# A change to a kernel

A Trainium2 kernel in Tile. Each change is traced through the code before it is run; then its result is given, and at the end why.

## The inputs

From the reference program:

~~~python
D_MODEL = 2048
BATCH = 1
SEQ = 256
DEPTH = 1
GRID_W = 64
WIN_H = 8
WIN_W = 16
Q_BLOCK = 128
HEAD_DIM = 128
NA_WIDTH = D_MODEL // 2
NA_HEADS = NA_WIDTH // HEAD_DIM
SSM_WIDTH = D_MODEL // 4
SSM_CH = 16
SSM_GROUPS = SSM_WIDTH // SSM_CH
SSM_STATE = 64
MEM_WIDTH = D_MODEL // 4
MEM_HEADS = 4
MEM_HEAD_DIM = MEM_WIDTH // MEM_HEADS
N_MEM = 256
MIX_WIDTH = NA_WIDTH + SSM_WIDTH + MEM_WIDTH
IN_WIDTH = 3 * NA_WIDTH + SSM_WIDTH + MEM_WIDTH
D_FF = 4 * D_MODEL
EPS = 1e-6
DT_MIN = 1e-3
DT_MAX = 1e-1
LAM_RE_MAX = -1e-4
kernel_name = "hybrid_natten_s5_memory_block"
_first_inputs = setup_inputs
_narrow_inputs = setup_inputs
~~~

The reference program's inputs, by name, type and shape:

~~~text
x: float32 [1, 256, 2048]
mem: float32 [1, 256, 2048]
norm_mix_pre: float32 [1, 2048]
w_in: float32 [1, 2048, 4096]
na_rpb: float32 [1, 8, 15, 31]
ssm_lam_re: float32 [1, 2, 32, 64]
ssm_lam_im: float32 [1, 2, 32, 64]
ssm_log_dt: float32 [1, 2, 32]
ssm_b_re: float32 [1, 2, 32, 64, 16]
ssm_b_im: float32 [1, 2, 32, 64, 16]
ssm_c_re: float32 [1, 2, 32, 16, 64]
ssm_c_im: float32 [1, 2, 32, 16, 64]
ssm_d: float32 [1, 32, 16]
w_glu: float32 [1, 512, 512]
b_glu: float32 [1, 512]
mem_norm: float32 [1, 2048]
w_mem_kv: float32 [1, 2048, 1024]
out_norm_na: float32 [1, 1024]
out_norm_ssm: float32 [1, 512]
out_norm_mem: float32 [1, 512]
w_out: float32 [1, 2048, 2048]
norm_mix_post: float32 [1, 2048]
norm_mlp_pre: float32 [1, 2048]
w_ff1: float32 [1, 2048, 8192]
w_ff2: float32 [1, 8192, 2048]
norm_mlp_post: float32 [1, 2048]
~~~

## The kernel

This version passes the check below.

~~~python
import math
from contextlib import ExitStack
import numpy as np
import concourse.bass as bass
import concourse.tile as tile
from concourse import mybir
from concourse._compat import with_exitstack
from concourse.masks import make_identity
F32 = mybir.dt.float32
F32R = mybir.dt.float32r
I32 = mybir.dt.int32
AF = mybir.ActivationFunctionType
ALU = mybir.AluOpType
AX = mybir.AxisListType
PSUM = bass.MemoryType.PSUM
S = 256
D = 2048
KT = D // 128
DFF = 4 * D
GRID_W = 64
WIN_H = 8
WIN_W = 16
NAH = 8
MEMH = 4
EPS = 1e-6
LAM_RE_MAX = -1e-4
SCALE = 128 ** -0.5
MASKED = -3.0e38
CH = 8
G1 = 14
HALF = DFF // 2 // 128
GLU_AT = 4
V_PRE, V_MEM, V_NA, V_SSM, V_MO, V_POST, V_MLP, V_BGLU, V_D, NV = 0, 16, 32, 40, 44, 48, 64, 80, 84, 88
def plan():
    p = []
    def k_outer(m, cols, rows=KT):
        for k in range(rows):
            p.extend((m, k, c) for c in cols)
    def out_outer(m, cols, ks):
        for c in cols:
            p.extend((m, k, c) for k in ks)
    k_outer("w_in", list(range(24, 28)) + list(range(28, 32)))
    k_outer("w_mem_kv", range(8), KT - 2)
    for cols in (range(4), range(4, 8)):
        for k in range(KT - 2, KT):
            p.extend(("w_mem_kv", k, c) for c in cols)
    for g in range(2):
        k_outer("w_in", range(16 + 4 * g, 20 + 4 * g))
        for h in range(4 * g, 4 * g + 4):
            out_outer("w_in", (h, 8 + h), range(KT))
    out_outer("w_out", range(16), range(12, 16))
    for o in range(0, 16, 2):
        if o == 2 * GLU_AT:
            out_outer("w_glu", range(4), range(4))
        out_outer("w_out", (o, o + 1), range(8))
    out_outer("w_out", range(16), range(8, 12))
    for h in range(2):
        b = HALF * h
        if h == 0:
            k_outer("w_ff1", range(b, b + G1))
            out_outer("w_ff1", range(b + G1, b + HALF), range(KT))
        else:
            out_outer("w_ff1", range(b, b + HALF), range(KT))
        for o in range(4):
            for k in range(b, b + HALF):
                p.extend(("w_ff2", k, c) for c in range(4 * o, 4 * o + 4))
    assert len(p) % CH == 0
    return p
def stream(mats):
    p = plan()
    out = np.empty((len(p) // CH, 128, CH, 128), np.float32)
    flat = {n: w.reshape(w.shape[0] // 128, 128, w.shape[1] // 128, 128) for n, w in mats.items()}
    for i, (m, k, c) in enumerate(p):
        out[i // CH, :, i % CH, :] = flat[m][k, :, c, :]
    return out.reshape(len(p) // CH, 128, CH * 128)
@with_exitstack
def hybrid_kernel(ctx: ExitStack, tc: tile.TileContext, A: dict, out: bass.AP, dbg=None):
    nc = tc.nc
    ctx.enter_context(tc.manual_schedule())
    mult, add, sub = ALU.mult, ALU.add, ALU.subtract
    clk = dict(V=0.0, G=0.0, A=0.0, E=0.0)
    chain = [None, 0.0]
    def book(e, cost):
        t = max(clk[e], clk["E"])
        if chain[0] is not None and chain[0] != e:
            t = max(t, chain[1])
        clk[e] = t + cost
        if chain[0] is not None:
            chain[:] = [e, t + cost + 200.0]
    class Engine:
        def __init__(self, e, raw):
            self.e, self.raw = e, raw
        def __getattr__(self, name):
            f = getattr(self.raw, name)
            e = self.e
            def call(o, *a, **kw):
                n = 1
                for d in o.shape[1:]:
                    n *= d
                if e == "E":
                    m = a[0].shape[-1]
                    if name == "transpose":
                        c = 110.0
                    elif a[0].dtype == F32R:
                        c = n * 0.4225
                    else:
                        c = max(n, 128) * 1.69 * (0.31 if m == 32 else 1.0) if n > 4 else 110.0
                elif name == "tensor_reduce":
                    c = 80 + 1.04 * a[0].shape[1] * a[0].shape[2]
                elif e == "A":
                    c = 175 + 0.76 * n
                elif e == "V":
                    c = (130 if n > 64 else 200) + n * {"tensor_copy": 0.52, "reciprocal": 8.0, "tensor_tensor_scan": 1.1,
                                   "tensor_scalar": 0.7, "memset": 0.3}.get(name, 1.04)
                else:
                    c = 150 + n * {"tensor_scalar": 1.1, "memset": 0.5, "tensor_copy": 1.6}.get(name, 2.25)
                book(e, c)
                return f(o, *a, **kw)
            return call
    V, G, ACT, PE = (Engine(e, r) for e, r in zip("VGAE", (nc.vector, nc.gpsimd, nc.scalar, nc.tensor)))
    const = ctx.enter_context(tc.tile_pool(name="const", bufs=1))
    wpool = ctx.enter_context(tc.tile_pool(name="wpool", bufs=3))
    small = ctx.enter_context(tc.tile_pool(name="small", bufs=4))
    ps = ctx.enter_context(tc.tile_pool(name="ps", bufs=1, space=PSUM))
    def acc():
        return ps.tile([128, 512], F32, name="acc", tag="bank", bufs=6)
    def att():
        return ps.tile([128, 512], F32, name="att", tag="bank", bufs=6)
    def big():
        return ps.tile([128, 1024], F32, name="big", tag="big", bufs=1)
    def tt(eng, o, a, b, op):
        eng.tensor_tensor(o, a, b, op=op)
    def stt(o, a, s, b, op0, op1):
        V.scalar_tensor_tensor(o, a, s, b, op0=op0, op1=op1)
    def ts(o, a, s1, op0, s2=None, op1=None, eng=None):
        if op1 is None:
            (eng or V).tensor_scalar(o, a, s1, None, op0=op0)
        else:
            (eng or V).tensor_scalar(o, a, s1, s2, op0=op0, op1=op1)
    def act(o, i, f=AF.Copy, **kw):
        ACT.activation(o, i, f, **kw)
    def split(h, l, src, g):
        act(h, src, AF.Copy, scale=g)
        stt(l, src, g, h.bitcast(F32), mult, sub)
    BD = const.tile([128, 2, 128], F32, name="BD")
    V.memset(BD, 0.0)
    dummy = small.tile([128, 2], F32, name="dummy", bufs=1)
    act(dummy, BD[:, 0, 0:2], AF.Exp)
    vecs = const.tile([128, NV], F32, name="vecs")
    nc.sync.dma_start(vecs, A["vecs"])
    lam = const.tile([128, 3, 32], F32, name="lam")
    nc.scalar.dma_start(lam, A["lam"])
    def keep_warm(p, n):
        for _ in range(n):
            PE.matmul(p[:, 0:128], BD[:, 0, :], BD[:, 1, :], start=True, stop=True, skip_group_check=True)
    keep_warm(acc(), 18)
    ident = const.tile([128, 128], F32, name="ident")
    make_identity(nc, ident)
    ones = const.tile([128, 2], F32, name="ones")
    G.memset(ones, 1.0)
    mhalf = const.tile([128, 2], F32, name="mhalf")
    G.memset(mhalf, -0.5)
    def col(base, i=0):
        return vecs[:, base + i:base + i + 1]
    tasks = []
    BACK = dict(V=2600.0, G=3000.0, A=2200.0)
    def spawn(gen, pri=1):
        i = sum(1 for t in tasks if t[0] <= pri)
        tasks.insert(i, [pri, gen, clk["E"]])
        return gen
    def live(gen):
        return any(t[1] is gen for t in tasks)
    def step(t):
        chain[:] = ["", clk["E"]]
        try:
            next(t[1])
            t[2] = chain[1]
        except StopIteration:
            tasks[:] = [u for u in tasks if u is not t]
        chain[0] = None
    def tick():
        for t in list(tasks):
            if any(clk[e] - clk["E"] > BACK[e] for e in BACK):
                break
            if t[2] <= clk["E"]:
                step(t)
    def drain(g):
        while live(g):
            for t in list(tasks):
                step(t)
    def wait_for(g):
        while live(g):
            yield
    wsrc = A["w"]
    NCHUNK = wsrc.shape[0]
    AHEAD, PREF = 2, 3
    before_dma, before_conv = {}, {}
    pool_share = [False]
    on_pool = {}
    class W:
        raw = {}
        con = {}
        cur, pos = -1, CH
        nd = nv = 0
    def w_dma(upto):
        while W.nd <= min(upto, NCHUNK - 1):
            c = W.nd
            for f in before_dma.pop(c, ()):
                f()
            W.raw[c] = wpool.tile([128, CH * 128], F32, name="wraw", tag="wraw", bufs=3)
            nc.sync.dma_start(W.raw[c], wsrc[c])
            W.nd += 1
    def w_conv(upto):
        while W.nv <= min(upto, NCHUNK - 1):
            c = W.nv
            w_dma(c)
            for f in before_conv.pop(c, ()):
                f()
            h = wpool.tile([128, CH * 128], F32R, name="wh", tag="wh", bufs=3)
            l = wpool.tile([128, CH * 128], F32R, name="wl", tag="wl", bufs=3)
            r = W.raw.pop(c)
            n = CH * 128
            cuts = [0, 256, n] if c == 0 else [0, n]
            back = {e: clk[e] - clk["E"] for e in "VG"}
            on_pool[c] = False
            for a, b in zip(cuts, cuts[1:]):
                act(h[:, a:b], r[:, a:b])
                tt(G if on_pool[c] else V, l[:, a:b], r[:, a:b], h[:, a:b].bitcast(F32), sub)
            W.con[c] = (h, l)
            W.nv += 1
            w_dma(c + PREF)
    def take(n):
        if W.pos == CH:
            if W.cur >= 0:
                del W.con[W.cur]
            W.cur += 1
            W.pos = 0
            w_conv(W.cur + AHEAD)
            if W.cur > 0:
                tick()
        elif W.pos == CH // 2:
            tick()
        h, l = W.con[W.cur]
        a, b = W.pos * 128, (W.pos + n) * 128
        W.pos += n
        return h[:, a:b], l[:, a:b]
    def mm3(o, wh, wl, xh, xl, start, stop):
        PE.matmul(o, wh, xh, start=start, stop=False, skip_group_check=True)
        PE.matmul(o, wh, xl, start=False, stop=False, skip_group_check=True)
        PE.matmul(o, wl, xh, start=False, stop=stop, skip_group_check=True)
    def mm_tok(o, fh, fl, wh, wl, start, stop):
        PE.matmul(o, fh, wh, start=start, stop=False, skip_group_check=True)
        PE.matmul(o, fh, wl, start=False, stop=False, skip_group_check=True)
        PE.matmul(o, fl, wh, start=False, stop=stop, skip_group_check=True)
    def rms(srcs, inv, name, bank=att, bcast=True, root=None, copy=True):
        p = bank()
        for t in range(2):
            for i, s in enumerate(srcs):
                PE.matmul(p[:, t:t + 1], s[:, t * 128:(t + 1) * 128], ones[:, 0:1], start=(i == 0),
                          stop=(i == len(srcs) - 1), skip_group_check=True)
        v = small.tile([128, 2], F32, name="rv", tag="rv")
        ts(v, p[:, 0:2], inv, mult, EPS, add)
        r = const.tile([128, 2], F32, name="rs_" + name)
        (root or rsqrt)(r, v)
        yield
        if not bcast:
            return r, None
        p = bank()
        for t in range(2):
            PE.matmul(p[:, 256 + t * 128:256 + (t + 1) * 128], r[:, t:t + 1].to_broadcast([128, 128]), ident,
                      start=True, stop=True, skip_group_check=True)
        if not copy:
            return r, p[:, 256:512]
        b = const.tile([128, 256], F32, name="rb_" + name, tag="rb", bufs=3)
        act(b, p[:, 256:512])
        yield
        return r, b
    def run(g):
        while True:
            try:
                next(g)
            except StopIteration as e:
                return e.value
    def rsqrt(r, v):
        h = small.tile([128, 2], I32, name="rh", tag="rh")
        y = small.tile([128, 2], F32, name="ry", tag="ry")
        t = small.tile([128, 2], F32, name="rt", tag="rt")
        ts(h, v.bitcast(I32), 1, ALU.logical_shift_right)
        ts(y.bitcast(I32), h, -1.0, mult, 1597463007.0, add)
        ts(v, v, 0.5, mult)
        for i in range(3):
            tt(V, t, y, y, mult)
            stt(t, t, 1.0 if i < 2 else -1.0, v, mult, mult)
            stt(r if i == 2 else y, t, -1.5 if i < 2 else 1.5, y, add, mult)
    def rsqrt_pool(r, v):
        y = small.tile([128, 2], F32, name="ry", tag="ry")
        t = small.tile([128, 2], F32, name="rt", tag="rt")
        tt(G, y, v, mhalf, ALU.pow)
        tt(V, t, y, y, mult)
        stt(t, t, -0.5, v, mult, mult)
        stt(r, t, 1.5, y, add, mult)
    A1 = ExitStack()
    A2 = ExitStack()
    a1 = A1.enter_context(tc.tile_pool(name="a1", bufs=1, side="left"))
    a2 = A2.enter_context(tc.tile_pool(name="a2", bufs=1, side="right"))
    xH = a1.tile([128, KT, 256], F32R, name="xH", tag="x16", bufs=2)
    xL = a1.tile([128, KT, 256], F32R, name="xL", tag="x16", bufs=2)
    xst, mst = {}, {}
    sums = {}
    def stage_in(store, src, k0, k1):
        q = k0 // 4
        if q not in store:
            store[q] = a1.tile([128, 4, 256], F32, name="xst", tag="xst", bufs=2)
        nc.sync.dma_start(store[q][:, k0 - 4 * q:k1 - 4 * q, :], src[:, k0:k1, :])
    def sumsq(name, src, eng=None, **kw):
        if name not in sums:
            sums[name] = a1.tile([128, 256], F32, name="sum_" + name, tag="sums", bufs=2)
            act(sums[name], src, AF.Square, **kw)
            return
        q = a1.tile([128, 256], F32, name="sq", tag="sq", bufs=2)
        act(q, src, AF.Square, **kw)
        tt(G, sums[name], sums[name], q, add)
    def x_prep(k):
        src = xst[k // 4][:, k % 4, :]
        split(xH[:, k, :], xL[:, k, :], src, col(V_PRE, k))
        sumsq("x", src)
    memS = {}
    def m_prep(k):
        src = mst[k // 4][:, k % 4, :]
        m = a1.tile([128, 2, 256], F32R, name="memS", tag="asb", bufs=4)
        memS[k] = m
        split(m[:, 0, :], m[:, 1, :], src, col(V_MEM, k))
        sumsq("m", src)
    for k0, k1 in ((0, 1), (1, 2), (2, 4), (4, 8), (8, 12), (12, 16)):
        before_dma.setdefault(k0, []).append(lambda k0=k0, k1=k1: stage_in(xst, A["xT"], k0, k1))
    for k0 in range(0, 16, 4):
        before_dma.setdefault(14 + k0, []).append(lambda k0=k0: stage_in(mst, A["memT"], k0, k0 + 4))
    for k in range(KT):
        before_conv.setdefault(k, []).append(lambda k=k: x_prep(k))
        before_conv.setdefault(16 + k, []).append(lambda k=k: m_prep(k))
    n32 = [0]
    def t32(name):
        return const.tile([128, 32], F32, name=name)
    lr, th, r2, lbr, lbi, cfr, cfi = (t32(n) for n in ("lr", "th", "r2", "lbr", "lbi", "cfr", "cfi"))
    pw = const.tile([128, 7, 2, 32], F32, name="pw")
    def s32(name):
        return small.tile([128, 32], F32, name=name, tag=name, bufs=1)
    def exp32(o, x):
        t, n, r, p = s32("et"), s32("en"), s32("er"), s32("ep")
        ni = small.tile([128, 32], I32, name="eni", tag="eni", bufs=1)
        ts(t, x, -87.0, ALU.max, 88.0, ALU.min)
        ts(n, t, 1.4426950408889634, mult, 12582912.0, add)
        ts(n, n, -12582912.0, add)
        stt(r, n, -0.693359375, t, mult, add)
        stt(r, n, 2.12194440054690583e-4, r, mult, add)
        ts(p, r, 1.0 / 5040, mult)
        for c in (1.0 / 720, 1.0 / 120, 1.0 / 24, 1.0 / 6, 0.5, 1.0):
            stt(p, p, c, r, add, mult)
        ts(n, n, 127.0, add, 8388608.0, mult)
        V.tensor_copy(ni, n)
        stt(o, p, 1.0, ni.bitcast(F32), add, mult)
    def lam_task():
        LR, LI, LD = lam[:, 0, :], lam[:, 1, :], lam[:, 2, :]
        dt, mag = s32("dt"), s32("mag")
        exp32(dt, LD)
        yield
        ts(lr, LR, LAM_RE_MAX, ALU.min)
        tt(V, mag, lr, dt, mult)
        exp32(mag, mag)
        yield
        tt(V, th, LI, dt, mult)
        k, r, y, sn, cs = s32("k"), s32("r"), s32("y"), s32("sn"), s32("cs")
        ts(k, th, 2 / math.pi, mult, 12582912.0, add)
        ts(k, k, -12582912.0, add)
        stt(r, k, -1.5703125, th, mult, add)
        stt(r, k, -4.837512969970703125e-4, r, mult, add)
        stt(r, k, -(math.pi / 2 - 1.5703125 - 4.837512969970703125e-4), r, mult, add)
        tt(V, y, r, r, mult)
        sc = [(-1.0) ** i / math.factorial(2 * i + 1) for i in range(6)]
        cc = [(-1.0) ** i / math.factorial(2 * i) for i in range(7)]
        ts(sn, y, sc[5], mult)
        for i in range(4, 0, -1):
            stt(sn, sn, sc[i], y, add, mult)
        tt(V, sn, sn, r, mult)
        tt(V, sn, sn, r, add)
        ts(cs, y, cc[6], mult)
        for i in range(5, 0, -1):
            stt(cs, cs, cc[i], y, add, mult)
        ts(cs, cs, 1.0, add)
        yield
        q, c, s, t = s32("q"), s32("c"), s32("s"), s32("t")
        ts(q, k, 0.25, mult, 12582912.0, add)
        ts(q, q, -12582912.0, add)
        stt(k, q, -4.0, k, mult, add)
        tt(V, q, k, k, mult)
        ts(y, q, 1.0, ALU.is_equal)
        tt(V, k, k, y, mult)
        ts(y, q, 0.0, ALU.is_equal)
        ts(q, q, 4.0, ALU.is_equal)
        tt(V, y, y, q, sub)
        tt(V, c, cs, y, mult)
        tt(V, t, sn, k, mult)
        tt(V, c, c, t, sub)
        tt(V, s, sn, y, mult)
        tt(V, t, cs, k, mult)
        tt(V, s, s, t, add)
        tt(V, lbr, mag, c, mult)
        tt(V, lbi, mag, s, mult)
        tt(V, r2, mag, mag, mult)
        pc, psn = c, s
        for l in range(7):
            a, b = pw[:, l, 0, :], pw[:, l, 1, :]
            tt(V, t, psn, psn, mult)
            tt(V, a, pc, pc, mult)
            tt(V, a, a, t, sub)
            stt(b, pc, 2.0, psn, mult, mult)
            if l == 0:
                tt(V, k, a, a, mult)
                tt(V, t, b, b, mult)
                tt(V, k, k, t, add)
                ts(k, k, -0.5, mult, 1.5, add)
                tt(V, a, a, k, mult)
                tt(V, b, b, k, mult)
            pc, psn = a, b
            if l in (0, 3):
                yield
        yield
        den, a, b = k, s32("ca"), s32("cb")
        li = LI
        tt(V, den, lr, lr, mult)
        tt(V, t, li, li, mult)
        tt(V, den, den, t, add)
        V.reciprocal(den, den)
        ts(r, lbr, -1.0, add)
        tt(V, a, r, lr, mult)
        tt(V, b, lbi, li, mult)
        tt(V, a, a, b, add)
        tt(V, cfr, a, den, mult)
        tt(V, a, lbi, lr, mult)
        tt(V, b, r, li, mult)
        tt(V, a, a, b, sub)
        tt(V, cfi, a, den, mult)
        yield
    def idx(ut, d):
        return slice(ut * 8 + d * 4, ut * 8 + d * 4 + 4)
    bpad, cpad = {}, {}
    def load_b(ut):
        bpad[ut] = a2.tile([128, 2, 2, 4, 32], F32, name="bpad", tag="bpad", bufs=1)
        nc.sync.dma_start(bpad[ut], A["b"][:, ut])
    def load_c(ut):
        cpad[ut] = a2.tile([128, 2, 2, 4, 32], F32, name="cpad", tag="cpad", bufs=1)
        nc.sync.dma_start(cpad[ut], A["c"][:, ut])
    W1, W1T, CC, TAB, HH = {}, {}, {}, {}, {}
    TABOK, units = set(), []
    def bc4(x, d, ut):
        return x[:, idx(ut, d)][:, :, None].to_broadcast([128, 4, 32])
    def prep_b(ut):
        load_b(ut)
        w = W1[ut] = a2.tile([128, 2, 2, 4, 64], F32, name="W1", tag="W1", bufs=1)
        b = bpad[ut]
        for d in range(2):
            ob = w[:, d, :, :, 32:64] if d == 0 else w[:, d, :, :, 0:32]
            ol = w[:, d, :, :, 0:32] if d == 0 else w[:, d, :, :, 32:64]
            t = a2.tile([128, 2, 4, 32], F32, name="pt", tag="pt", bufs=1)
            for (o, s, r_, i_) in ((ob, b[:, d], cfr, cfi), (ol, ob, lbr, lbi)):
                tt(V, t, s, bc4(i_, d, ut)[:, None].to_broadcast([128, 2, 4, 32]), mult)
                tt(V, o, s, bc4(r_, d, ut)[:, None].to_broadcast([128, 2, 4, 32]), mult)
                tt(V, o[:, 0], o[:, 0], t[:, 1], sub)
                tt(V, o[:, 1], o[:, 1], t[:, 0], add)
                yield
        yield
        wt = W1T[ut] = a2.tile([128, 2, 2, 2, 128], F32, name="W1T", tag="W1T", bufs=2)
        for d in range(2):
            p = att()
            for c in range(2):
                for h in range(2):
                    PE.transpose(p[:, (2 * c + h) * 128:(2 * c + h + 1) * 128],
                                 w[:, d, c, 2 * h:2 * h + 2, :].rearrange("p a b -> p (a b)"), ident)
            act(wt[:, d].rearrange("p a b c -> p (a b c)"), p)
            yield
    def prep_c(ut):
        load_c(ut)
        c = cpad[ut]
        cc = CC[ut] = a2.tile([128, 2, 2, 2, 4, 32], F32, name="CC", tag="CC", bufs=1)
        for d in range(2):
            C, L = cc[:, d, 0], cc[:, d, 1]
            G.tensor_copy(C[:, 0], c[:, d, 0])
            ts(C[:, 1], c[:, d, 1], -1.0, mult, 0.0, add, eng=G)
            t = a2.tile([128, 2, 4, 32], F32, name="pt2", tag="pt2", bufs=1)
            tt(G, t, C, bc4(lbi, d, ut)[:, None].to_broadcast([128, 2, 4, 32]), mult)
            tt(G, L, C, bc4(lbr, d, ut)[:, None].to_broadcast([128, 2, 4, 32]), mult)
            tt(G, L[:, 0], L[:, 0], t[:, 1], add)
            tt(G, L[:, 1], L[:, 1], t[:, 0], sub)
            yield
    def k0(ut):
        p = att()
        w, cc = W1[ut], CC[ut]
        for d in range(2):
            for q in range(4):
                b = (32, 64) if d == 0 else (0, 32)
                for c in range(2):
                    PE.matmul(p[32 * q:32 * q + 32, d * 32:d * 32 + 32], w[:, d, c, q, b[0]:b[1]],
                              cc[:, d, 0, c, q, :], start=(c == 0), stop=(c == 1), skip_group_check=True,
                              tile_position=(0, 32 * q))
        for q in range(4):
            r = slice(32 * q, 32 * q + 32)
            act(BD[r, :, r], p[r, 0:64].rearrange("p (a b) -> p a b", a=2))
        stt(BD, ident[:, None, :].to_broadcast([128, 2, 128]), col(V_D, ut), BD, mult, add)
    def table(ut, d):
        T = TAB[ut, d] = a2.tile([128, 2, 4, 128], F32, name="tab", tag="tab", bufs=2)
        t = a2.tile([128, 2, 4, 64], F32, name="tabt", tag="tabt", bufs=1)
        G.memset(T[:, 0, :, 0:1], 1.0)
        G.memset(T[:, 1, :, 0:1], 0.0)
        for l in range(7):
            k = 1 << l
            def p(c):
                return pw[:, l, c, idx(ut, d)][:, None, :, None].to_broadcast([128, 2, 4, k])
            E, O = T[:, :, :, 0:k], T[:, :, :, k:2 * k]
            tt(G, t[:, :, :, 0:k], E, p(1), mult)
            tt(G, O, E, p(0), mult)
            tt(G, O[:, 0], O[:, 0], t[:, 1, :, 0:k], sub)
            tt(G, O[:, 1], O[:, 1], t[:, 0, :, 0:k], add)
            if l in (3, 4, 5):
                yield
        yield
        TABOK.add((ut, d))
    uT = a2.tile([128, 4, 256], F32, name="uT")
    U2 = a2.tile([128, 8, 128], F32, name="U2")
    def unit(ut, d):
        X = big()
        X5 = X.rearrange("p (h c s m) -> p h c s m", h=2, c=2, s=2)
        for c in range(2):
            for q in range(4):
                h = 64 * (q % 2)
                PE.matmul(X5[:, q % 2, c, q // 2, :], W1T[ut][h:h + 64, d, c, q // 2, :], U2[h:h + 64, 2 * ut + q // 2, :],
                          start=True, stop=True, skip_group_check=True)
        T = TAB[ut, d]
        AB = a2.tile([128, 2, 2, 512], F32, name="AB", tag="AB", bufs=2)
        a, b = AB[:, 0], AB[:, 1]
        a4 = a.rearrange("p c (q m) -> p c q m", q=4)
        b4 = b.rearrange("p c (q m) -> p c q m", q=4)
        for c in range(2):
            Xc = X5[:, :, c].rearrange("p h s m -> p s h m")
            tt(V, a4[:, c].rearrange("p (s h) m -> p s h m", s=2), Xc,
               T[:, 0].rearrange("p (s h) m -> p s h m", s=2), mult)
            tt(V, b4[:, c].rearrange("p (s h) m -> p s h m", s=2), Xc,
               T[:, 1].rearrange("p (s h) m -> p s h m", s=2), mult)
        big_free.append(1)
        yield
        tt(V, a[:, 0], a[:, 0], b[:, 1], add if d == 0 else sub)
        tt(V, a[:, 1], a[:, 1], b[:, 0], sub if d == 0 else add)
        for q in range(4):
            i = ut * 8 + d * 4 + q
            for c in range(2):
                z = a[:, c, q * 128:(q + 1) * 128]
                if d:
                    z = z[:, ::-1]
                V.tensor_tensor_scan(z, r2[:, i:i + 1].to_broadcast([128, 128]), z, 0.0, op0=mult, op1=add)
            if q == 0:
                yield
        yield
        Hd = HH[ut, d] = a2.tile([128, 2, 4, 128], F32, name="H", tag="H", bufs=2)
        tt(V, Hd, a4, T[:, 0][:, None].to_broadcast([128, 2, 4, 128]), mult)
        tt(G, b4, a4, T[:, 1][:, None].to_broadcast([128, 2, 4, 128]), mult)
        units.append(1)
        tt(G, Hd[:, 0], Hd[:, 0], b4[:, 1], sub if d == 0 else add)
        tt(G, Hd[:, 1], Hd[:, 1], b4[:, 0], add if d == 0 else sub)
        yield
    yg = a2.tile([128, 4, 256], F32, name="yg")
    yHL = {}
    def ssm_out(ut):
        p = att()
        for i in range(2):
            PE.matmul(p[:, i * 128:(i + 1) * 128], BD[:, i, :], uT[:, ut, i * 128:(i + 1) * 128], start=(i == 0),
                      stop=False, skip_group_check=True)
        for i in range(2):
            for d in range(2):
                lam_c = (d == 0) == (i == 0)
                for c in range(2):
                    for q in range(4):
                        o0, h0, n = (0, 0, 128) if not lam_c else (1, 0, 127) if d == 0 else (0, 1, 127)
                        PE.matmul(p[32 * q:32 * q + 32, i * 128 + o0:i * 128 + o0 + n],
                                  CC[ut][:, d, 1 if lam_c else 0, c, q, :], HH[ut, d][:, c, q, h0:h0 + n],
                                  start=False, stop=(d == 1 and c == 1), skip_group_check=True,
                                  tile_position=(0, 32 * q))
        y = a2.tile([128, 256], F32, name="gy", tag="gy", bufs=1)
        t = a2.tile([128, 256], F32, name="gt", tag="gt", bufs=1)
        act(y, p[:, 0:256])
        act(t, p[:, 0:256], AF.Square)
        h_free.update((2 * ut, 2 * ut + 1))
        yield
        ts(t, t, 0.044715, mult, 1.0, add, eng=G)
        tt(G, t, t, y, mult)
        act(t, t, AF.Tanh, scale=math.sqrt(2.0 / math.pi))
        yield
        stt(yg[:, ut, :], t, 1.0, y, add, mult)
        if dbg:
            dbg(f"y{ut}", y)
        yield
    ssm_done = []
    def tab_task():
        for n in range(8):
            while n - len(units) >= 2:
                yield
            yield from table(n // 2, n % 2)
    prepb, prepc, k0s, unit_end, big_free = set(), set(), set(), set(), []
    def until(f):
        while not f():
            yield
    def prep_task():
        for ut in range(4):
            yield from until(lambda: ut == 0 or ut - 1 in k0s)
            yield from prep_b(ut)
            prepb.add(ut)
    def unit_task(par):
        for n in range(par, 8, 2):
            ut, d = n // 2, n % 2
            yield from until(lambda: ssm_done and ut in prepb and (ut, d) in TABOK and len(big_free) == n
                             and n - len(units) < 2 and (n < 2 or n - 2 in h_free))
            yield from unit(ut, d)
            unit_end.add(n)
    h_free = set()
    def ssm_task():
        for ut in range(4):
            yield from prep_c(ut)
            yield from until(lambda: ut in prepb)
            k0(ut)
            k0s.add(ut)
            yield
            yield from until(lambda: 2 * ut + 1 in unit_end)
            yield from ssm_out(ut)
        yield from ssm_fin()
    def ssm_fin():
        yHL["H"] = a2.tile([128, 4, 256], F32R, name="yH", tag="AB", bufs=2)
        yHL["L"] = a2.tile([128, 4, 256], F32R, name="yL", tag="AB", bufs=2)
        half = const.tile([128, 1], F32, name="half")
        V.memset(half, 0.5)
        for ut in range(4):
            split(yHL["H"][:, ut, :], yHL["L"][:, ut, :], yg[:, ut, :], half)
            yield
    def att_task(qk, vt, bias, hl, name, gcol):
        q, k = qk[:, 0, :], qk[:, 1, :]
        p = att()
        for t in range(2):
            PE.matmul(p[:, t * 256:(t + 1) * 256], q[:, t * 128:(t + 1) * 128], k, start=True, stop=True,
                      skip_group_check=True)
        P = a1.tile([128, 2, 256], F32, name="P", tag="asb", bufs=4)
        Pf = P.rearrange("p a b -> p (a b)")
        if bias is None:
            ts(Pf, p, -SCALE, mult)
        else:
            stt(Pf, p, -SCALE, bias.rearrange("p a b -> p (a b)"), mult, sub)
        mn = small.tile([128, 2], F32, name="mn", tag="mn")
        sm = small.tile([128, 2], F32, name="sm", tag="sm")
        V.tensor_reduce(mn, P, axis=AX.X, op=ALU.min)
        for t in range(2):
            act(P[:, t, :], P[:, t, :], AF.Exp, bias=mn[:, t:t + 1], scale=-1.0, accum_out=sm[:, t:t + 1])
        yield
        V.reciprocal(sm, sm)
        for t in range(2):
            ts(P[:, t, :], P[:, t, :], sm[:, t:t + 1], mult)
        yield
        p = att()
        for kt in range(2):
            for t in range(2):
                PE.transpose(p[:, kt * 256 + t * 128:kt * 256 + (t + 1) * 128], P[:, t, kt * 128:(kt + 1) * 128],
                             ident)
        PT = a1.tile([128, 2, 256], F32, name="PT", tag="asb", bufs=4)
        act(PT.rearrange("p a b -> p (a b)"), p)
        yield
        p = att()
        for kt in range(2):
            PE.matmul(p[:, 0:256], vt[:, kt, :], PT[:, kt, :], start=(kt == 0), stop=(kt == 1),
                      skip_group_check=True)
        if gcol is None:
            act(hl, p[:, 0:256])
        else:
            split(hl[0], hl[1], p[:, 0:256], gcol)
        sumsq(name, p[:, 0:256])
        yield
    def first():
        yield from lam_task()
        spawn(tab_task(), 7)
        spawn(prep_task(), 6)
        spawn(unit_task(0), 4)
        spawn(unit_task(1), 4)
    spawn(first(), 2)
    st = spawn(ssm_task(), 5)
    st_rx = {}
    def rx_task():
        yield
        st_rx["t"], st_rx["b"] = yield from rms([sums["x"]], 1.0 / D, "x", acc)
    pu = big()
    pq = [att(), att()]
    def g0out(o):
        return pu[:, o * 256:(o + 1) * 256] if o < 4 else pq[(o - 4) // 2][:, (o % 2) * 256:(o % 2) * 256 + 256]
    for k in range(KT):
        if k == 14:
            rx = spawn(rx_task(), pri=1)
        for o in range(8):
            wh, wl = take(1)
            mm3(g0out(o), wh, wl, xH[:, k, :], xL[:, k, :], start=(k == 0 and o % 2 == 0), stop=(k == KT - 1))
    qkm = a1.tile([128, MEMH, 2, 256], F32, name="qkm")
    drain(rx)
    def g0_evac():
        b = st_rx["b"]
        tt(V, uT, pu.rearrange("p (a b) -> p a b", a=4), b[:, None, :].to_broadcast([128, 4, 256]), mult)
        for j in range(2):
            tt(V, qkm[:, 2 * j:2 * j + 2, 0, :], pq[j].rearrange("p (a b) -> p a b", a=2),
               b[:, None, :].to_broadcast([128, 2, 256]), mult)
        yield
        for q in range(4):
            for i in range(2):
                o = U2[64 * (q % 2) + 32 * i:64 * (q % 2) + 32 * i + 32, q // 2:8:2, :]
                s = uT[32 * q:32 * q + 32, :, i * 128:(i + 1) * 128]
                if i:
                    act(o, s)
                else:
                    V.tensor_copy(o, s)
            if q == 1:
                yield
        ssm_done.append(1)
        if dbg:
            dbg("uT", uT.rearrange("p a b -> p (a b)"))
        yield
    ge = spawn(g0_evac(), pri=1)
    def rm_task():
        yield
        st_rx["mt"], st_rx["mb"] = yield from rms([sums["m"]], 1.0 / D, "m")
    pk = [acc(), acc()]
    pv = [acc(), acc()]
    def mem_k(k):
        for o in range(4):
            wh, wl = take(1)
            m = memS[k]
            mm3(pk[o // 2][:, (o % 2) * 256:(o % 2) * 256 + 256], wh, wl, m[:, 0, :], m[:, 1, :],
                start=(k == 0 and o % 2 == 0), stop=(k == KT - 1))
    def mem_v(k):
        wh, wl = take(4)
        m = memS[k]
        for t in range(2):
            s = slice(t * 128, (t + 1) * 128)
            mm_tok(pv[t], m[:, 0, s], m[:, 1, s], wh, wl, start=(k == 0), stop=(k == KT - 1))
    for k in range(KT):
        if k == 14:
            rm = spawn(rm_task(), pri=1)
        if k < KT - 2:
            mem_k(k)
            mem_v(k)
    for f in (mem_k, mem_v):
        for k in range(KT - 2, KT):
            f(k)
    drain(ge)
    drain(rm)
    pool_share[0] = True
    mixm = a1.tile([128, 2, MEMH, 256], F32R, name="mixm")
    yna = a1.tile([128, NAH, 256], F32, name="yna")
    rsX, rbX = st_rx["t"], st_rx["b"]
    memt = []
    vm = a1.tile([128, 2, 512], F32, name="v", tag="v", bufs=2)
    for j in range(2):
        tt(V, qkm[:, 2 * j:2 * j + 2, 1, :], pk[j].rearrange("p (a b) -> p a b", a=2),
           st_rx["mb"][:, None, :].to_broadcast([128, 2, 256]), mult)
    for t in range(2):
        act(vm[:, t, :], pv[t], AF.Copy, scale=st_rx["mt"][:, t:t + 1])
    def mem_task():
        for h in range(MEMH):
            yield from att_task(qkm[:, h], vm[:, :, h * 128:(h + 1) * 128], None, (mixm[:, 0, h, :], mixm[:, 1, h, :]),
                                "mo", col(V_MO, h))
        r, b = yield from rms([sums["mo"]], 1.0 / 512, "mo")
        st_rx["mo"] = b
    mt = spawn(mem_task(), pri=1)
    naT = []
    biasT = {}
    def load_bias(h):
        biasT[h] = a1.tile([128, 2, 256], F32, name="bias", tag="xst", bufs=2)
        nc.sync.dma_start(biasT[h], A["bias"][h])
    for g in range(2):
        pv2 = [acc(), acc()]
        for k in range(KT):
            wh, wl = take(4)
            for t in range(2):
                s = slice(t * 128, (t + 1) * 128)
                mm_tok(pv2[t], xH[:, k, s], xL[:, k, s], wh, wl, start=(k == 0), stop=(k == KT - 1))
        vt = a1.tile([128, 2, 512], F32, name="v", tag="v", bufs=2)
        for t in range(2):
            act(vt[:, t, :], pv2[t], AF.Copy, scale=rsX[:, t:t + 1])
        for h in range(4 * g, 4 * g + 4):
            load_bias(h)
            pp = acc()
            for j in range(2):
                for k in range(KT):
                    wh, wl = take(1)
                    mm3(pp[:, j * 256:(j + 1) * 256], wh, wl, xH[:, k, :], xL[:, k, :], start=(k == 0),
                        stop=(k == KT - 1))
            qk = a1.tile([128, 2, 256], F32, name="qk", tag="qk", bufs=2)
            tt(V, qk, pp.rearrange("p (a b) -> p a b", a=2), rbX[:, None, :].to_broadcast([128, 2, 256]), mult)
            hh = h % 4
            naT.append(spawn(att_task(qk, vt[:, :, hh * 128:(hh + 1) * 128], biasT[h], yna[:, h, :], "na", None),
                             pri=1))
    drain(mt)
    acc1 = a1.tile([128, 16, 256], F32, name="acc1", tag="x16", bufs=2)
    mixn = a1.tile([128, 2, NAH, 256], F32R, name="mixn", tag="x16", bufs=2)
    def na_fin():
        for h in range(NAH):
            yield from wait_for(naT[h])
            split(mixn[:, 0, h, :], mixn[:, 1, h, :], yna[:, h, :], col(V_NA, h))
            yield
        r, b = yield from rms([sums["na"]], 1.0 / 1024, "na")
        st_rx["na"] = b
    nf = spawn(na_fin(), pri=1)
    def pair2(ap, o):
        return ap[:, o:o + 2, :].rearrange("p a b -> p (a b)")
    for o in range(0, 16, 2):
        pp = acc()
        for j in range(2):
            for k in range(4):
                wh, wl = take(1)
                mm3(pp[:, j * 256:(j + 1) * 256], wh, wl, mixm[:, 0, k, :], mixm[:, 1, k, :], start=(k == 0),
                    stop=(k == 3))
        tt(V, acc1[:, o:o + 2, :], pp.rearrange("p (a b) -> p a b", a=2),
           st_rx["mo"][:, None, :].to_broadcast([128, 2, 256]), mult)
    drain(nf)
    mixs = {}
    def glu():
        yH, yL = yHL["H"], yHL["L"]
        pz = [acc(), acc()]
        for o in range(4):
            for k in range(4):
                wh, wl = take(1)
                mm3(pz[o // 2][:, (o % 2) * 256:(o % 2) * 256 + 256], wh, wl, yH[:, k, :], yL[:, k, :],
                    start=(k == 0), stop=(k == 3))
        def fin():
            hb = const.tile([128, 4], F32, name="hb")
            ts(hb, vecs[:, V_BGLU:V_BGLU + 4], 0.5, mult)
            g4 = const.tile([128, 4], F32, name="g4")
            ts(g4, vecs[:, V_SSM:V_SSM + 4], 0.25, mult)
            for o in range(4):
                t = a2.tile([128, 256], F32, name="gt", tag="gt", bufs=1)
                act(t, pz[o // 2][:, (o % 2) * 256:(o % 2) * 256 + 256], AF.Tanh, bias=hb[:, o:o + 1], scale=0.5)
                stt(yg[:, o, :], t, 1.0, yg[:, o, :], add, mult)
                sumsq("s", yg[:, o, :], scale=0.25)
                if o % 2:
                    yield
            yield
            r, b = yield from rms([sums["s"]], 1.0 / 512, "s")
            mixs["H"] = a2.tile([128, 4, 256], F32R, name="mixsH", tag="AB", bufs=2)
            mixs["L"] = a2.tile([128, 4, 256], F32R, name="mixsL", tag="AB", bufs=2)
            for o in range(4):
                tt(V, yg[:, o, :], yg[:, o, :], b, mult)
                split(mixs["H"][:, o, :], mixs["L"][:, o, :], yg[:, o, :], g4[:, o:o + 1])
                yield
            if dbg:
                dbg("ys", yg.rearrange("p a b -> p (a b)"))
        return spawn(fin(), pri=1)
    gl = None
    for o in range(0, 16, 2):
        if o == 2 * GLU_AT:
            drain(st)
            gl = glu()
        pp = acc()
        for j in range(2):
            for k in range(8):
                wh, wl = take(1)
                mm3(pp[:, j * 256:(j + 1) * 256], wh, wl, mixn[:, 0, k, :], mixn[:, 1, k, :], start=(k == 0),
                    stop=(k == 7))
        t = a1.tile([128, 2, 256], F32, name="wt", tag="asb", bufs=4)
        tt(V, t, pp.rearrange("p (a b) -> p a b", a=2), st_rx["na"][:, None, :].to_broadcast([128, 2, 256]), mult)
        tt(G, acc1[:, o:o + 2, :], acc1[:, o:o + 2, :], t, add)
    drain(gl)
    pool_share[0] = False
    last = {}
    s2 = a1.tile([128, 2, 256], F32, name="s2")
    def post2(o):
        yield
        a = acc1[:, o:o + 2, :]
        if o == 0:
            act(s2, a, AF.Square)
        else:
            q = a1.tile([128, 2, 256], F32, name="sq2", tag="asb", bufs=4)
            act(q, a, AF.Square)
            if o < 12:
                tt(G, s2, s2, q, add)
            else:
                last[o] = q
        for j in range(2):
            ts(acc1[:, o + j, :], acc1[:, o + j, :], col(V_POST, o + j), mult, 0.0, add, eng=G)
        yield
    for o in range(0, 16, 2):
        pp = acc()
        for j in range(2):
            for k in range(4):
                wh, wl = take(1)
                mm3(pp[:, j * 256:(j + 1) * 256], wh, wl, mixs["H"][:, k, :], mixs["L"][:, k, :], start=(k == 0),
                    stop=(k == 3))
            if o == 14:
                tt(V, acc1[:, o + j, :], pp[:, j * 256:(j + 1) * 256], acc1[:, o + j, :], add)
        if o < 14:
            a = acc1[:, o:o + 2, :]
            tt(V, a, pp.rearrange("p (a b) -> p a b", a=2), a, add)
            pt = spawn(post2(o), 1)
    drain(pt)
    A2.close()
    B = ExitStack()
    bp = B.enter_context(tc.tile_pool(name="bp", bufs=1, side="right"))
    x1 = bp.tile([128, KT, 256], F32, name="x1")
    for k in range(0, KT, 4):
        nc.sync.dma_start(x1[:, k:k + 4, :], A["xT"][:, k:k + 4, :])
    hH = bp.tile([128, KT, 256], F32R, name="hH")
    hL = bp.tile([128, KT, 256], F32R, name="hL")
    q = a1.tile([128, 2, 256], F32, name="sq2", tag="asb", bufs=4)
    for j in range(2):
        act(q[:, j, :], acc1[:, 14 + j, :], AF.Square)
    q12 = last[12]
    r1, b1 = run(rms([s2[:, 0, :], s2[:, 1, :], q12[:, 0, :], q12[:, 1, :], q[:, 0, :], q[:, 1, :]], 1.0 / D, "r1",
                     root=rsqrt_pool, copy=False))
    for j in (14, 15):
        act(acc1[:, j, :], acc1[:, j, :], AF.Copy, scale=col(V_POST, j))
    if dbg:
        dbg("m1", acc1.rearrange("p a b -> p (a b)"))
    def h_prep(k):
        t = acc1[:, k, :]
        tt(V, t, t, b1, mult)
        tt(V, x1[:, k, :], x1[:, k, :], t, add)
        split(hH[:, k, :], hL[:, k, :], x1[:, k, :], col(V_MLP, k))
    for k in range(3):
        h_prep(k)
    pg = [acc() for _ in range(4)] + [att()]
    pb = big()
    pg += [pb[:, 0:512], pb[:, 512:1024]]
    def g1out(o):
        return pg[o // 2][:, (o % 2) * 256:(o % 2) * 256 + 256]
    for k in range(KT):
        if 0 < k < KT - 2:
            h_prep(k + 2)
        for o in range(G1):
            wh, wl = take(1)
            mm3(g1out(o), wh, wl, hH[:, k, :], hL[:, k, :], start=(k == 0 and o % 2 == 0), stop=(k == KT - 1))
    A1.close()
    C = ExitStack()
    cp = C.enter_context(tc.tile_pool(name="cp", bufs=1, side="left"))
    fH = cp.tile([128, HALF, 256], F32R, name="fH", tag="fH")
    fL = cp.tile([128, HALF, 256], F32R, name="fL", tag="fL")
    x1t = cp.tile([128, 2, D], F32, name="x1t")
    facc = cp.tile([128, 2, D], F32, name="facc")
    g3t = {}
    def load_g3(o):
        g3t[o] = cp.tile([128, 512], F32, name="g3", tag="g3", bufs=2)
        nc.sync.dma_start(g3t[o], A["g3"][:, o * 512:(o + 1) * 512].to_broadcast([128, 512]))
    fs = small.tile([128, 2, 4], F32, name="fs", bufs=1)
    def f_evac(src, o):
        r = cp.tile([128, 512], F32, name="fr", tag="fr", bufs=2)
        f = cp.tile([128, 512], F32, name="ff", tag="ff", bufs=2)
        act(r, src, AF.Relu)
        tt(V, f, r, r, mult)
        act(pair2(fH, o), r, AF.Square)
        tt(V, pair2(fL, o), f, pair2(fH, o).bitcast(F32), sub)
    def g1_evac():
        for o in range(0, G1, 2):
            src = pg[o // 2][:, 0:512]
            f_evac(src, o)
            yield
    s3 = cp.tile([128, 256], F32, name="s3")
    def x1_task():
        for k in range(KT):
            if k == 0:
                act(s3, x1[:, 0, :], AF.Square)
            else:
                q = cp.tile([128, 256], F32, name="sq3", tag="sq3", bufs=1)
                act(q, x1[:, k, :], AF.Square)
                tt(G, s3, s3, q, add)
            if k % 2 == 1:
                p = att()
                for t in range(2):
                    for j in range(2):
                        PE.transpose(p[:, t * 256 + j * 128:t * 256 + (j + 1) * 128],
                                     x1[:, k - 1 + j, t * 128:(t + 1) * 128], ident)
                act(x1t[:, :, (k - 1) * 128:(k + 1) * 128], p.rearrange("p (t n) -> p t n", t=2))
                yield
        rt, _ = yield from rms([s3], 1.0 / D, "r2", bcast=False)
        st_rx["r2"] = rt
    ge = spawn(g1_evac(), 2)
    for half in range(2):
        o0 = G1 if half == 0 else 0
        for o in range(o0, HALF, 2):
            if half == 0 and o == o0 + 4:
                drain(ge)
                xt = spawn(x1_task(), 3)
            pp = acc()
            for j in range(2):
                for k in range(KT):
                    wh, wl = take(1)
                    mm3(pp[:, j * 256:(j + 1) * 256], wh, wl, hH[:, k, :], hL[:, k, :], start=(k == 0),
                        stop=(k == KT - 1))
            f_evac(pp, o)
        if half == 0:
            drain(xt)
        for o in range(4):
            po = [acc(), acc()]
            for k in range(HALF):
                wh, wl = take(4)
                for t in range(2):
                    s = slice(t * 128, (t + 1) * 128)
                    mm_tok(po[t], fH[:, k, s], fL[:, k, s], wh, wl, start=(k == 0), stop=(k == HALF - 1))
            c = slice(o * 512, (o + 1) * 512)
            if half == 1:
                load_g3(o)
            for t in range(2):
                if half == 0:
                    act(facc[:, t, c], po[t])
                else:
                    tt(V, facc[:, t, c], po[t], facc[:, t, c], add)
                    q = cp.tile([128, 512], F32, name="ff", tag="ff", bufs=2)
                    act(q, facc[:, t, c], AF.Square, accum_out=fs[:, t, o:o + 1])
                    if o < 3:
                        tt(G, facc[:, t, c], facc[:, t, c], g3t[o][:, :], mult)
        if half == 0:
            fH = cp.tile([128, HALF, 256], F32R, name="fH", tag="fH")
            fL = cp.tile([128, HALF, 256], F32R, name="fL", tag="fL")
    rt = st_rx["r2"]
    r22, r24, v, r = (small.tile([128, 2], F32, name=n, bufs=1) for n in ("r22", "r24", "fv", "fr2"))
    tt(V, r22, rt, rt, mult)
    tt(V, r24, r22, r22, mult)
    lastf = [cp.tile([128, 512], F32, name="fr", tag="fr", bufs=2) for _ in range(2)]
    V.tensor_reduce(v, fs, axis=AX.X, op=add)
    tt(V, v, v, r24, mult)
    ts(v, v, 1.0 / D, mult, EPS, add)
    rsqrt_pool(r, v)
    tt(V, r, r, r22, mult)
    o, c = 3, slice(3 * 512, 4 * 512)
    for t in range(2):
        tt(G, lastf[t], facc[:, t, c], g3t[3][:, :], mult)
    for o in range(4):
        for t in range(2):
            c = slice(o * 512, (o + 1) * 512)
            if o == 1:
                act(facc[:, t, c], facc[:, t, c], AF.Copy, scale=r[:, t:t + 1])
                tt(G, facc[:, t, c], facc[:, t, c], x1t[:, t, c], add)
            else:
                stt(facc[:, t, c], facc[:, t, c] if o < 3 else lastf[t], r[:, t:t + 1], x1t[:, t, c], mult, add)
    for o in (0, 2, 1, 3):
        for t in range(2):
            c = slice(o * 512, (o + 1) * 512)
            nc.sync.dma_start(out[t, :, c], facc[:, t, c])
    C.close()
    B.close()
PERM = np.concatenate([np.arange(0, S, 2), np.arange(1, S, 2)])
def arrange(inputs):
    I = {k: np.asarray(v) for k, v in inputs.items()}
    f = lambda n: I[n][0]
    def fmajor(a):
        return np.ascontiguousarray(a.T.reshape(KT, 128, a.shape[0]).transpose(1, 0, 2))
    def cols(v):
        return v.reshape(-1, 128).T
    A = {}
    A["w"] = stream({n: f(n) for n in ("w_in", "w_mem_kv", "w_glu", "w_out", "w_ff1", "w_ff2")})
    A["xT"] = fmajor(I["x"][0][PERM])
    A["memT"] = fmajor(I["mem"][0])
    A["vecs"] = np.ascontiguousarray(np.concatenate(
        [cols(f(n)) for n in ("norm_mix_pre", "mem_norm", "out_norm_na", "out_norm_ssm", "out_norm_mem",
                              "norm_mix_post", "norm_mlp_pre", "b_glu")] + [cols(f("ssm_d").reshape(-1))], axis=1))
    A["g3"] = np.ascontiguousarray(f("norm_mlp_post").reshape(1, D))
    def per_state(v):
        return v.reshape(2, 4, 4, 2, 64).transpose(3, 4, 1, 0, 2).reshape(128, 32)
    ldt = np.broadcast_to(f("ssm_log_dt")[:, :, None], (2, 32, 64))
    A["lam"] = np.ascontiguousarray(np.stack([per_state(f("ssm_lam_re")), per_state(f("ssm_lam_im")), per_state(ldt)],
                                             axis=1))
    def blocks(re, im):
        z = np.zeros((2, 64, 4, 2, 2, 4, 2, 16), np.float32)
        for c, a in enumerate((re, im)):
            a = a.reshape(2, 4, 4, 2, 64, 16).transpose(3, 4, 1, 0, 2, 5)
            for j in range(2):
                z[j, :, :, :, c, :, j, :] = a[j]
        return z.reshape(128, 4, 2, 2, 4, 32)
    A["b"] = blocks(f("ssm_b_re"), f("ssm_b_im"))
    A["c"] = blocks(f("ssm_c_re").transpose(0, 1, 3, 2), f("ssm_c_im").transpose(0, 1, 3, 2))
    rows = S // GRID_W
    kh, kw = min(WIN_H, rows), WIN_W
    t = np.arange(S)
    r, c = t // GRID_W, t % GRID_W
    r0, c0 = np.clip(r - kh // 2, 0, rows - kh), np.clip(c - kw // 2, 0, GRID_W - kw)
    inside = ((r[None] >= r0[:, None]) & (r[None] < r0[:, None] + kh)
              & (c[None] >= c0[:, None]) & (c[None] < c0[:, None] + kw))
    dr = np.clip(r[None] - r[:, None] + WIN_H - 1, 0, 2 * WIN_H - 2)
    dc = np.clip(c[None] - c[:, None] + WIN_W - 1, 0, 2 * WIN_W - 2)
    b = np.where(inside[None], f("na_rpb")[:, dr, dc], np.float32(MASKED))
    b = b[:, PERM][:, :, PERM].reshape(NAH, 2, 128, S).transpose(0, 2, 1, 3)
    A["bias"] = np.ascontiguousarray(b.astype(np.float32, copy=False))
    return A
def kernel(**inputs):
    import concourse.bacc as bacc
    from concourse.bass_utils import run_bass_kernel_spmd
    arrays = {f"in_{k}_dram": v for k, v in arrange(inputs).items()}
    nc = bacc.Bacc("TRN2", target_bir_lowering=False, num_devices=1)
    A = {k[3:-5]: nc.dram_tensor(k, v.shape, mybir.dt.from_np(v.dtype), kind="ExternalInput").ap()
         for k, v in arrays.items()}
    out = nc.dram_tensor("out_0_dram", (2, 128, D), F32, kind="ExternalOutput").ap()
    with tile.TileContext(nc) as tc:
        hybrid_kernel(tc, A, out)
    r = run_bass_kernel_spmd(nc, [arrays], core_ids=[0])
    y = np.asarray(r.results[0]["out_0_dram"])
    return np.ascontiguousarray(y.transpose(1, 0, 2)).reshape(1, S, D)
~~~

## The check

Each version is built for the chip and then run in the instruction-level simulator with its race detector on. The run must end, and the outputs must be finite and agree with the reference within bounds. A version can fail by a data race, a semaphore race, a deadlock, NaN or inf, wrong values, a read of memory that it has not written, or a refusal by the build. The simulator fills memory that was never written with NaN and refuses most reads of bytes that still belong to an earlier tile. Tile gives a tile its slot at its first write; tiles of one tag take their slots in the order in which the code first writes them, while other ready work may be reordered; a deadlock over slots is found when the kernel is built. The race detector takes semaphore waits and drains, with what follows from them, as order. Queue order serves between TensorE's matmuls and transposes, except in the row-tile case below; on another engine it does not order a compute instruction's write after an earlier compute instruction's read, whatever the distance. It also counts as data races, when nothing orders them, two engines on one PSUM bank and 32-partition quadrant, reads included; two matmuls from different row tiles of one tiling mode into one bank and quadrant; and two Pool instructions in which different Q7 cores both read or both write the same 16 partitions, the cores being counted from each operand's start partition. A wait on an engine's compute instruction covers its earlier compute instructions. Most reads of SBUF or PSUM bytes last written under another tensor's name are refused, padding included.

## Change 1, to the kernel above

~~~diff
--- before.py
+++ after.py
@@ -164,9 +164,9 @@
         return vecs[:, base + i:base + i + 1]
     tasks = []
     BACK = dict(V=2600.0, G=3000.0, A=2200.0)
-    def spawn(gen, pri=1):
+    def spawn(gen, pri=1, uses="VA"):
         i = sum(1 for t in tasks if t[0] <= pri)
-        tasks.insert(i, [pri, gen, clk["E"]])
+        tasks.insert(i, [pri, gen, clk["E"], uses])
         return gen
     def live(gen):
         return any(t[1] is gen for t in tasks)
@@ -180,9 +180,7 @@
         chain[0] = None
     def tick():
         for t in list(tasks):
-            if any(clk[e] - clk["E"] > BACK[e] for e in BACK):
-                break
-            if t[2] <= clk["E"]:
+            if t[2] <= clk["E"] and all(clk[e] - clk["E"] < BACK[e] for e in t[3]):
                 step(t)
     def drain(g):
         while live(g):
@@ -603,7 +601,7 @@
             while n - len(units) >= 2:
                 yield
             yield from table(n // 2, n % 2)
-    prepb, prepc, k0s, unit_end, big_free = set(), set(), set(), set(), []
+    prepb, prepc, k0s, unit_end, big_free, lam_done = set(), set(), set(), set(), [], []
     def until(f):
         while not f():
             yield
@@ -621,6 +619,7 @@
             unit_end.add(n)
     h_free = set()
     def ssm_task():
+        yield from until(lambda: lam_done)
         for ut in range(4):
             yield from prep_c(ut)
             yield from until(lambda: ut in prepb)
@@ -680,12 +679,13 @@
         yield
     def first():
         yield from lam_task()
-        spawn(tab_task(), 7)
-        spawn(prep_task(), 6)
-        spawn(unit_task(0), 4)
-        spawn(unit_task(1), 4)
-    spawn(first(), 2)
-    st = spawn(ssm_task(), 5)
+        lam_done.append(1)
+        spawn(tab_task(), 7, "G")
+        spawn(prep_task(), 6, "VA")
+        spawn(unit_task(0), 4, "VG")
+        spawn(unit_task(1), 4, "VG")
+    spawn(first(), 2, "V")
+    st = spawn(ssm_task(), 5, "GA")
     st_rx = {}
     def rx_task():
         yield
~~~

### Trace

1. The diff, hunk by hunk.
   - `spawn` gains `uses="VA"`, and a task record becomes `[pri, gen, clk["E"], uses]`.
   - `tick` drops the `break` taken when any of V, G, A is over its limit. Each task is now stepped when `t[2] <= clk["E"]` and the engines in its own `t[3]` are under `BACK`.
   - A list `lam_done` is added, and `ssm_task` waits on it before `prep_c(0)`.
   - `first` appends to `lam_done`, then spawns tab ("G"), prep ("VA") and two units ("VG"). `first` itself is "V" and `ssm_task` is "GA".
   - No tile, tag, shape, slice or engine operand is altered. Only the order in which the Python emits task steps moves. Among the tags touched by that order: `bank` (6), `big` (1), `tab`, `AB`, `H`, `W1T` (2 each), `CC`, `W1`, `bpad`, `cpad` (1 each), `asb` (4), `xst` and `qk` (2).

2. Record handling. `step` uses `t[1]` and `t[2]`, `live` uses `t[1]`, and `drain` ignores the gates. The unpacking `set(), set(), set(), set(), [], []` gives six values for six names. Engine letters in every `uses` string are keys of `BACK`. Nothing fails in Python here.

3. Could `prep_c(0)` read `lbr`, `lbi` before `lam_task` writes them, now that "GA" lets `ssm_task` run while V is loaded? Under the old break, V's backlog held it off: a first lam step is about 15 operations at 233 ns, 3.5 us, over 2600. That shelter is gone. `yield from until(lambda: lam_done)` replaces it, and `lam_done.append(1)` comes after `lam_task` is exhausted, so all writes of `lbr`, `lbi`, `pw`, `cfr`, `cfi` are emitted. Tab, prep and units are spawned after the same point.

4. One-buffer chains.
   - `CC`, `cpad`: `prep_c(ut+1)` follows `ssm_out(ut)` in the same generator, so every reader of the old tile is already emitted.
   - `W1`, `bpad`: `prep_task` waits for `ut - 1 in k0s`; `k0` is the last reader of `W1`.
   - `W1T`: `prep_b(ut+2)` needs `k0(ut+1)`, which follows `ssm_out(ut)`, which needs `2 * ut + 1 in unit_end`.
   - `BD`: written by `k0(ut)` and read by `ssm_out(ut)`, both inside `ssm_task`.

5. `tab`, with tab now gated on G alone. `table(n)` is entered when `n - len(units) < 2`. For n=2, `len(units)` is at least 1, so one unit has emitted its last read of T. But `units` is a count: could unit 1 be the one counted while unit 0 still reads its table? Even n=2ut cannot start before `n - 2 in h_free`, and that update follows `2 * ut + 1 in unit_end` of the previous pair. So only the pair (2ut, 2ut+1) overlaps. Both carry "VG", and the even one comes first in the list.
   If the odd one passes the gate, the even one passed it first in that tick unless its `t[2]` is later. Steps one to three end on V, whose clock is monotonic, so an odd step emitted after an even step gets the later `t[2]`. The fourth step ends on G with the same property. The odd unit starts only after the even one's `big_free.append(1)`. It therefore cannot overtake, and `HH[ut, 0]` exists when `ssm_out` runs.

6. `bank`, the six PSUM slots. Every `att()` in a spawned task is read out before that step yields: `prep_b`, `k0`, `ssm_out`, each stage of `att_task`, `rms`, `x1_task`. Only main-line tiles persist. The tightest place is the start of the memory phase: `pq` 2, `pk` 2, `pv` 2, that is 6 of 6, until `g0_evac` emits its first step. An `att()` emitted then would wait on a V read that comes later: a build deadlock. Who could take one while `ge` is held by V?
   - `prep_task` is "VA", the same gate as `ge`. `ge` is at priority 1, ahead in the list, with `t[2]` equal to its spawn time, so it goes first.
   - units need `ssm_done`, appended by `ge`.
   - `rm` is also "VA" and behind `ge`.
   - `ssm_task` is "GA" and could reach `k0(0)` with V loaded. It needs `0 in prepb`.

7. Can `prepb` hold 0 before `ge` has stepped? Lam costs roughly 28 us of V. In the first group, a chunk takes PE 8 x 324 = 2.6 us, while V already owes 1195 + 396 = 1.6 us of it. About 1 us per chunk over 16 chunks, plus the 2.6 us allowance and one overhanging step, gives lam around 20 us by k=15. `drain(rx)` forces only the few rounds `rx_task` still needs. `prep_b(0)` needs about seven more steps after lam. So `prepb` is empty when `ge` is spawned, and later prep steps come after `ge`. Even with 0 present, the first tick after the spawn has only `pq` live, 2 of 6 slots, and `k0` fits. The slot cycle does not form.

8. `big`: `pu` holds it until `g0_evac`, and `unit` allocates only with `ssm_done`. Later units need `len(big_free) == n`, appended after the last read of X. `pb` comes after `drain(st)`.

9. `xst` and `qk`: `load_bias(h)` needs the first step of `att_task(h-2)` emitted. That task has 32 takes, about 10.4 us and 8 ticks, at priority 1. Could the new gates starve it? Its V and A are loaded only by tasks gated on V or A, save small V tails of `ssm_task` (396 ns each) and A tails of `ge`. V's weight work is 1.2 us per 2.6 us, so an overhanging step clears in a few ticks. Dropping G from the gate makes these tasks freer than before.

10. `asb`: a head holds one tile at a time, since P's transposes are emitted before PT is written. A head's chain is about 7.5 us against 10.4 us between spawns, so four slots suffice. `v`: memory heads done frees a slot for the g=1 `vt`, about 34 us of work in about 84 us.

11. `post2` and `s2`: all are "VA" in list order, so `post2(0)` writes `s2` before `post2(2)` adds. `drain(pt)` steps all older ones at least as often. `AB` reuse by `yH` follows all units, and that by `mixsH` follows `drain(st)` too. At `A2.close()` the leftover generators emit nothing.

12. Data ordering. Every cross-engine dependence goes through tiles that Tile tracks, so a different emission order changes which waits are made but not whether they exist. Accumulations into `sums` may change order, a rounding matter only.

13. Weighing. No certain fault was found. The riskiest new freedom is `ssm_task` running under "GA" while V is behind: its lambda reads are closed by `lam_done`, and its `k0` bank by `until(lambda: ut in prepb)` together with `ge`'s place ahead of prep. What remains is a slot deadlock from shifted timing in the bias or `asb` tags, estimated unlikely. The forecast is a pass.

Verdict before the run: it passes the check (chance of passing: 87 in 100).

### Result

The version passed the check.

## Why change 1 passed

A near version read memory that it had not written, or went out of bounds:

~~~text
RuntimeError: Attempt to read data for sbuf tensor lbi_117 (id: 19) accessed memory that's uninitialized
~~~

From that version to this one:

~~~diff
--- before.py
+++ after.py
@@ -602,5 +602,5 @@
                 yield
             yield from table(n // 2, n % 2)
-    prepb, prepc, k0s, unit_end, big_free = set(), set(), set(), set(), []
+    prepb, prepc, k0s, unit_end, big_free, lam_done = set(), set(), set(), set(), [], []
     def until(f):
         while not f():
@@ -620,4 +620,5 @@
     h_free = set()
     def ssm_task():
+        yield from until(lambda: lam_done)
         for ut in range(4):
             yield from prep_c(ut)
@@ -679,4 +680,5 @@
     def first():
         yield from lam_task()
+        lam_done.append(1)
         spawn(tab_task(), 7, "G")
         spawn(prep_task(), 6, "VA")
~~~

The easiest place to break is `prep_c(0)`. Its Pool line `tt(G, t, C, bc4(lbi, d, ut)...)` reads `lbi`, which `lam_task` writes only in its fourth step, at `tt(V, lbi, mag, s, mult)`.

In the passing kernel `first` stood ahead of `ssm_task` in the task list, and its first step (15 operations, about 3.4 us) pushed V past 2600. The old `break` then ended the tick before `ssm_task`. The new `tick` gates each task, beside `t[2]`, on the load of its own engines alone, and `ssm_task` is spawned with "GA", so V's backlog no longer holds it.

`yield from until(lambda: lam_done)` replaces that shelter. `lam_done.append(1)` follows `yield from lam_task()`, so every write of `lbr` and `lbi` is emitted before `prep_c(0)`.

The near version lacks exactly the list, the wait and the append. Its message names `lbi_117` as uninitialized, and `lbi` is the first table that `prep_c` reads. The instruction is not named, but the other reads of `lbi`, in `lam_task` and `prep_b`, are emitted only after its write, which leaves that Pool read. The deciding rule comes from the code and the message: the order of the generator steps is the order of the program, so a read emitted before its write has no producer to wait for.

On a chip. No chip run of this version is shown, and a pass in the simulator leaves that open.

The trace in hindsight. The forecast was right, and step 3 decided it: it found the lost shelter and the closing line.

Step 9 is false in "A tails of ge" as an exception to tasks "gated on V or A". `ge = spawn(g0_evac(), pri=1)` keeps the default "VA", so it is gated on both, and `drain(ge)` ends it before the head loop. Step 12 is too broad in "but not whether they exist": an order that emits a read before its write leaves that read no wait for the write, as the near version shows.

The other recounts hold: 15 operations in `exp32`, 118 in `lam_task` for about 28 us, 1195 and 396 ns, 2.6 us per chunk, 32 takes and 8 ticks.

Step 7's "around 20 us by k=15" and step 10's chain times are estimates. The result settles the doubts of steps 6, 9 and 10 about a slot deadlock for this schedule only.

To carry over. When a scheduler written in the kernel stops holding all tasks back on one engine's load, list what each task reads from another task's writes, and check that an explicit flag, set after the last write is emitted, replaces every order that the load had kept by accident.
